# A change to a kernel

A Trainium2 kernel in raw Bass. Each change is traced through the code before it is run; then its result is given, and at the end why.

## The inputs

From the reference program:

~~~python
D_MODEL = 1024
BATCH = 1
SEQ = 1024
DEPTH = 1
DEC_BATCH = 8
DEC_SEQ = 8
PAST_LEN = 4096
PAGE_SIZE = 128
N_HEADS = 8
HEAD_DIM = 64
N_KV_HEADS = 2
GROUP = N_HEADS // N_KV_HEADS
ATTN_DIM = N_HEADS * HEAD_DIM
KV_DIM = N_KV_HEADS * HEAD_DIM
N_IDX_HEADS = 4
IDX_DIM = 64
TOPK_MAX = 256
CONV_DIM = D_MODEL - ATTN_DIM
CONV_WIDTH = 3
MIX_DIM = ATTN_DIM + CONV_DIM
D_FF = 2816
PLE_DIM = 256
ROPE_THETA = 10000.0
RMS_EPS = 1e-6
Q_BLOCK = 128
_SPLITS = (ATTN_DIM, KV_DIM, KV_DIM, N_IDX_HEADS * IDX_DIM, IDX_DIM, N_IDX_HEADS, CONV_DIM, CONV_DIM, CONV_DIM)
PROJ_DIM = ATTN_DIM + 2 * KV_DIM + N_IDX_HEADS * IDX_DIM + IDX_DIM + N_IDX_HEADS + 3 * CONV_DIM
kernel_name = 'hybrid_dsa_shortconv_macaron_step'
_drawn_inputs = setup_inputs
def setup_inputs(seed: int = 0) -> dict:
    key = jax.random.key(seed)
    ks = jax.random.split(key, 32)
    f32 = jnp.float32
    n_pages = PAST_LEN // PAGE_SIZE
    n_pool = (DEC_BATCH * n_pages * 5) // 4
    def nrm(k, shape, scale):
        return jax.random.normal(k, shape, f32) * scale
    def gain(k, shape):
        return 1.0 + 0.05 * jax.random.normal(k, shape, f32)
    page_table = jax.random.permutation(ks[0], n_pool)[:DEC_BATCH * n_pages].reshape(DEC_BATCH, n_pages).astype(jnp.int32)
    return {
        'x_prompt': nrm(ks[1], (BATCH, SEQ, D_MODEL), 1.0),
        'x_sample': nrm(ks[2], (DEC_BATCH, DEC_SEQ, D_MODEL), 1.0),
        'cache_k': nrm(ks[3], (DEPTH, n_pool, PAGE_SIZE, N_KV_HEADS, HEAD_DIM), 1.0),
        'cache_v': nrm(ks[4], (DEPTH, n_pool, PAGE_SIZE, N_KV_HEADS, HEAD_DIM), 1.0),
        'cache_idx_k': nrm(ks[5], (DEPTH, n_pool, PAGE_SIZE, IDX_DIM), 1.0),
        'state_conv': nrm(ks[6], (DEPTH, DEC_BATCH, CONV_WIDTH - 1, CONV_DIM), 1.0),
        'page_table': page_table,
        'p_prompt': nrm(ks[7], (DEPTH, BATCH, SEQ, PLE_DIM), 1.0),
        'p_sample': nrm(ks[8], (DEPTH, DEC_BATCH, DEC_SEQ, PLE_DIM), 1.0),
        'g_ffn1': gain(ks[9], (DEPTH, D_MODEL)),
        'w1_gate': nrm(ks[10], (DEPTH, D_MODEL, D_FF), D_MODEL ** -0.5),
        'w1_up': nrm(ks[11], (DEPTH, D_MODEL, D_FF), D_MODEL ** -0.5),
        'w1_down': nrm(ks[12], (DEPTH, D_FF, D_MODEL), D_FF ** -0.5),
        'g_mix': gain(ks[13], (DEPTH, D_MODEL)),
        'w_in': nrm(ks[14], (DEPTH, D_MODEL, PROJ_DIM), D_MODEL ** -0.5),
        'conv_w': nrm(ks[15], (DEPTH, CONV_WIDTH, CONV_DIM), CONV_WIDTH ** -0.5),
        'w_out': nrm(ks[16], (DEPTH, MIX_DIM, D_MODEL), MIX_DIM ** -0.5),
        'g_ffn2': gain(ks[17], (DEPTH, D_MODEL)),
        'w2_gate': nrm(ks[18], (DEPTH, D_MODEL, D_FF), D_MODEL ** -0.5),
        'w2_up': nrm(ks[19], (DEPTH, D_MODEL, D_FF), D_MODEL ** -0.5),
        'w2_down': nrm(ks[20], (DEPTH, D_FF, D_MODEL), D_FF ** -0.5),
        'g_ple': gain(ks[21], (DEPTH, D_MODEL)),
        'w_ple_gate': nrm(ks[22], (DEPTH, D_MODEL, D_MODEL), D_MODEL ** -0.5),
        'w_ple_proj': nrm(ks[23], (DEPTH, PLE_DIM, D_MODEL), PLE_DIM ** -0.5),
        'g_final': gain(ks[24], (D_MODEL,)),
    }
def setup_inputs(seed=0):
    import zlib
    import numpy as np
    out = dict(_drawn_inputs(seed))
    spreads = {}
    factors = {'g_ffn2': 3.735, 'g_ple': 7.362}
    for name, (base, spread) in spreads.items():
        noise = np.random.default_rng([zlib.crc32(name.encode()), seed]).standard_normal(out[name].shape)
        drawn = base * np.exp(spread * noise) if base else spread * noise
        out[name] = __import__('jax').numpy.asarray(drawn.astype(out[name].dtype))
    for name, factor in factors.items():
        out[name] = (out[name] * factor).astype(out[name].dtype)
    return out
~~~

## The kernel

This version passes the check below. Parts that the changes do not touch are left out, as marked.

~~~python
import numpy as np
import concourse.bass as bass
from concourse import mybir
from contextlib import ExitStack
f32, f32r, bf16, i32 = mybir.dt.float32, mybir.dt.float32r, mybir.dt.bfloat16, mybir.dt.int32
fp16 = mybir.dt.float16
ALU, ACT, AX = mybir.AluOpType, mybir.ActivationFunctionType, mybir.AxisListType
D, FF = 1024, 2816
SEQ, NB, DT = 1024, 8, 8
NS = NB * DT
T = SEQ + NS
KT, FT = D // 128, FF // 128
# ... lines 13 to 23 left out
CHUNKS = ((0, 1), (2,))
# ... lines 25 to 33 left out
K_RING, V_RING = 3, 8
# ... lines 35 to 47 left out
    return [(o, min(step, n - o)) for o in range(0, n, step)]
def idx_pieces(b):
    return even_pieces(128 * (b + 1), 512 if b < 4 else 448)
def qk_pieces(b):
    return even_pieces(128 * (b + 1), 512)
def page_groups(b):
    return [(o, min(4, b + 1 - o)) for o in range(0, b + 1, 4)]
# ... lines 55 to 61 stand in the diff
        at.setdefault(spots[min(len(spots) - 1, k * len(spots) // max(len(groups), 1))], []).extend(g)
    out = []
    for i, e in enumerate(main):
        out.append(e)
        out += at.get(i, [])
    return out
class Plan:
# ... lines 69 to 76 left out
    def product(self, kind, w, c, *key):
        pn = len(self.products)
        self.products.append((kind, w, c, key))
        if w is not None:
            self.first_use.setdefault(w, pn)
            self.last_use[w] = pn
        return [("p", pn, j) for j in range(PARTS[c])][-1 if kind == "pj" else 0:]
    def down(self, f, pair, c, k=None):
        out = []
        for q in range(4):
            out.append(("d", f, pair, c, q))
            if k is not None:
                out += [("sq", k, c, 2 * q), ("sq", k, c, 2 * q + 1)]
        return out
    def one_chunk(self, f):
        out = []
        for j in range(FT):
            out += self.product("gate", self.weight("gu", f, j, 0), 2, f, j)
            if j and j % 2 == 0:
                out += self.down(f, j // 2 - 1, 2)
# ... lines 97 to 113 stand in the diff
            w = self.weight("ring", t)
            for c in CHUNKS[g]:
                out += self.product("in", w, c, t)
        return out
    def out_proj(self, g):
        out = []
        for m in range(N_OUT):
            w = self.weight("ring", N_IN + m)
            for c in CHUNKS[g]:
                out += self.product("out", w, c, m) + [("sq", 2, c, m)]
        return out
    def embeds(self, g, rows):
        out = []
# ... lines 127 to 133 stand in the diff
        return groups if apart else [e for g in groups for e in g]
    def prompt(self, blocks):
        units = [(b, r) for b in blocks for r in range(8)]
        groups = []
        for s in range(len(units) + 2):
            now, one, two = [units[i] if 0 <= i < len(units) else None for i in (s, s - 1, s - 2)]
            qk = [("qk", *now, i) for i in range(len(qk_pieces(now[0])))] if now else []
            tr = [("ptr", *one, i) for i in range(len(page_groups(one[0])))] if one else []
            pv = [("pv", *two)] if two else []
            if s == 0:
                groups += [[("qb", now[0])], [], []]
            elif now and now[1] == 4 and now[0] + 1 in blocks:
                groups.append([("qb", now[0] + 1)])
            for i in range(max(len(qk), len(tr), 1)):
                groups.append(qk[i:i + 1] + (pv if i == 0 else []) + tr[i:i + 1])
        return groups
    def samples(self):
        logits, slot, at = [], {}, {}
        for ch in range(16):
            for i in range(5 if ch % 4 == 3 else 4):
                slot["kq", ch, i] = len(logits)
                logits.append((ch, i))
        piece = lambda k: ("kq", *divmod(k, 4))
        put = lambda s, e: at.setdefault(s, []).append(e)
        for ch in range(16):
            n = 5 if ch % 4 == 3 else 4
            end = slot["kq", ch, n - 1]
# ... lines 161 to 168 stand in the diff
            put(end, (1, ("smax", ch)))
            put(end + 1 + n, (2, ("ov", ch)))
            if ch % 4 == 3:
                put(end + 2, (5, ("vw", ch // 4)))
                put(end + 3, (5, ("vf", ch // 4)))
                put(end + 1 + n, (2.5, ("vo", ch // 4)))
        for k in range(K_RING, 64):
            s = slot[piece(k - K_RING)]
# ... lines 177 to 183 stand in the diff
    def order(self):
        squares = lambda k, c: [[("sq", k, c, m)] for m in range(KT)]
        flat = lambda groups: [e for g in groups for e in g]
        scales = lambda k, c, ms: [("scale", k, c, m) for m in ms]
        second = flat(squares(0, 1))
        ev = [("begin",)] + flat(squares(0, 0)) + [("weights", 0), ("sums", 0, 0), ("diag", 0, 0)] + second[:4] + [("spread", 0, 0)]
        ev += scales(0, 0, range(4)) + second[4:] + scales(0, 0, range(4, KT)) + [("weights", 1)]
        first = self.two_chunks(0, range(FT))
        ev += first[:1] + [("sums", 0, 1), ("diag", 0, 1)] + first[1:2] + [("spread", 0, 1)] + scales(0, 1, range(KT))
        first = first[2:]
        first = weave(first, [[("ga", i)] for i in range(NB * PAGES // 2)], 1, 140)
        ev += weave(first, squares(0, 2) + [[("sums", 0, 2)]], 20, 120)
        ev += self.down(0, PAIRS - 1, 0, 1)
        last = self.down(0, PAIRS - 1, 1, 1)
        ev += last[:6] + [("sums", 1, 0), ("diag", 1, 0)] + last[6:] + [("spread", 1, 0)] + [("scale", 1, 0, m) for m in range(KT)]
        ev += [("spill", 0), ("rtab", 0), ("il", 0), ("il", 1)]
        first = weave(self.in_proj(0), self.norm(1, 1, True), 0, 2)
# ... lines 201 to 209 left out
        first = self.one_chunk(0)
        search = [[("st", j)] for j in range(10, 32)] + [[("sties", i)] for i in range(7)]
        groups = self.samples()
        for i in range(K_RING):
            search[2 + 2 * i] += groups[i]
        search[10] += [("qs",)] + groups[K_RING]
        groups = groups[K_RING + 1:]
        for j in range(32):
            groups[2 + 2 * j].append(("bt", "A", j))
# ... lines 219 to 222 left out
        first = weave(first, groups + units + [[], [("mix", 0)], [("back", 0)]], 45, -2)
        ev += weave(first, search, 2, 44)
        first = self.out_proj(0)
        ev += first[:3] + self.down(0, PAIRS - 1, 2, 1) + [("spill", 1), ("rtab", 1)]
        ev += weave(first[3:], self.norm(1, 2, True), 0, 6)
        first = weave(self.in_proj(1), [[]] + self.norm(2, 0, True) + self.norm(2, 1, True), 0, 20)
# ... lines 229 to 231 left out
        first = self.two_chunks(1, range(FT - 2))
# ... lines 233 to 241 left out
        first = self.two_chunks(1, range(FT - 2, FT))
        ev += weave(first, self.norm(2, 2, True), 0, 8) + self.down(1, PAIRS - 1, 0) + self.down(1, PAIRS - 1, 1)
        first = self.one_chunk(1)
        side = squares(3, 0) + self.norm(3, 0, True) + squares(3, 1) + self.norm(3, 1, True) + [[("pe", 0)], [("pe", 1)]]
        ev += weave(first, side, 16, 90)
        first = self.embeds(0, range(4))
        ev += first[:2] + self.down(1, PAIRS - 1, 2, 3) + weave(first[2:], self.norm(3, 2, True), 0, 6)
# ... lines 249 to 255 stand in the diff
    def with_weights(self, events):
        self.items, self.pos = [], {}
        out, held, loads = [], [], []
        since = [2]
        def due(slot, *name):
            held.append((slot, name))
# ... lines 262 to 272 left out
        for e in events:
            names = [name for _, name in held]
            needed = []
            if e[0] == "p":
                kind, w, c, key = self.products[e[1]]
                needed = [("pp", key[0] // 4)] if kind == "pj" else [("w", w)]
# ... lines 279 to 293 left out
            if self.ends(e):
# ... lines 295 to 297 left out
                if kind == "up" and key[1] == 0 and c:
# ... lines 299 to 312 left out
    def n(self, kind, *key):
        return self.count[kind][key]
    def total(self, kind):
        return len(self.count.get(kind, ()))
    def number(self):
# ... lines 318 to 322 left out
        for e in self.events:
            kind = e[0]
            if self.ends(e):
                name, w, c, key = self.products[e[1]]
                if name == "gate":
# ... lines 328 to 339 left out
                elif name in ("out", "pg", "pj"):
                    add(name, *key, c)
            elif kind == "d":
                for m in (2 * e[4], 2 * e[4] + 1):
                    add("down", *e[1:4], m)
            elif kind == "sq":
                add("sq", *e[1:])
# ... lines 347 to 362 left out
def program(nc, t_in, t_out, x_spill, idx_flat):
# ... lines 364 to 368 left out
    with ctx:
        def at(name, shape, dt, offset):
            return nc.alloc_sbuf_tensor_at(name, shape, dt, offset=16512 + offset)
        def sem(name):
            return ctx.enter_context(nc.semaphore(name))
        XA, XNA, XB, XNB, H, P, FREE = 63488, 81920, 118784, 135168, 167936, 180736, 197120
# ... lines 375 to 408 left out
        xn_hi = [at("xna_hi", [128, KT, WIDTH[0]], f32r, XNA), at("xnb_hi", [128, KT, WIDTH[1]], f32r, XNB)]
        xn_lo = [at("xna_lo", [128, KT, WIDTH[0]], f32r, XNA + 18432), at("xnb_lo", [128, KT, WIDTH[1]], f32r, XNB + 16384)]
        xnf = [at("xna_f", [128, KT, WIDTH[0]], f32, XNA + 18432), at("xnb_f", [128, KT, WIDTH[1]], f32, XNB + 16384)]
# ... lines 412 to 414 left out
        sq = [at(f"sq{s}", [128, 512], f32, FREE + 2048 * s) for s in range(3)]
# ... lines 416 to 418 left out
        iqT = [at("iqT_a", [128, 2, WIDTH[0]], f32, H), at("iqT_b", [128, 2, WIDTH[1]], f32, H + 3584)]
        vT = [at("vT_a", [128, WIDTH[0]], f32, H + 4608), at("vT_b", [128, WIDTH[1]], f32, H + 7680)]
        iwT = [at("iwT_a", [128, WIDTH[0]], f32, H + 4608), at("iwT_b", [128, WIDTH[1]], f32, H + 7680)]
        ikT = at("ikT", [128, SEQ], f32, P)
        kT_hi, kT_lo = at("kT_hi", [128, SEQ], f32r, P + 4096), at("kT_lo", [128, SEQ], f32r, P + 8192)
        V = at("V", [128, 8, 128], f32, P + 12288)
# ... lines 425 to 431 stand in the diff
                  4: at("score4", [128, 640], f32, FREE), 5: at("score5", [128, 768], f32, FREE + 2560),
                  6: at("score6", [128, 896], f32, FREE + 5632), 7: at("score7", [128, 1024], f32, FREE + 9216)}
        S0 = at("S0", [128, HW], f32, FREE)
        s_hits = at("s_hits", [128, HW], bf16, FREE + 8224)
        smask = at("smask", [128, HW], bf16, FREE + 8448)
        s_cands, s_drops, s_extra = at("s_cands", [128, 32], i32, FREE + 12352), at("s_drops", [128, 32], i32, FREE + 12480), at("s_extra", [128, 8], f32, FREE + 12608)
        b_cands, b_drops, b_extra = at("b_cands", [128, 32], i32, FREE + 15360), at("b_drops", [128, 32], i32, FREE + 15488), at("b_extra", [128, 8], f32, FREE + 15616)
        idxp = [at(f"idxp{s}", [128, 4, 512], f32, XNB + 8192 * s) for s in range(2)]
        R = [at(f"R{s}", [128, 2, 512], f32, XNB + 16384 + 4096 * s) for s in range(2)]
        iqbd = at("iqbd", [128, 4, 64], f32, XNB + 24576)
        WT = at("WT", [128, 2, 128], f32, XNB + 25600)
# ... lines 443 to 449 stand in the diff
        equal = [at("equal_a", [128, 512], bf16, XNA + 17152), at("equal_b", [128, 1024], bf16, FREE + 13312)]
        ties = [at("ties_a", [128, 512], fp16, XNA + 18176), at("ties_b", [128, 1024], fp16, XNB + 28928)]
        Sx = [[at(f"Sx_a{s}", [128, 512], f32, XNA + 2048 * s) for s in range(2)], [at(f"Sx_b{s}", [128, 1024], f32, XNB + 4096 * s) for s in range(2)]]
        PT = [[at(f"PT_a{s}", [128, 4, 128], f32, XNA + 4096 + 2048 * s) for s in range(2)],
              [at(f"PT_b{s}", [128, 8, 128], f32, XNB + 8192 + 4096 * s) for s in range(2)]]
        q_at = (XNA + 8192, XNB + 16384)
        qb_hi = [[at(f"qb_hi{g}{s}", [128, 4, 128], f32r, q_at[g] + 4096 * s) for s in range(2)] for g in range(2)]
        qb_lo = [[at(f"qb_lo{g}{s}", [128, 4, 128], f32r, q_at[g] + 4096 * s + 2048) for s in range(2)] for g in range(2)]
        inv = [at("inv_a", [128, 128], f32, XNA + 16384), at("inv_b", [128, 128], f32, XNB + 24576)]
        above = at("above", [128, HW], bf16, XNA + 6144)
        cum = at("cum", [128, HW], fp16, XNA + 10272)
        Sa = [at(f"Sa{s}", [128, 1024 + NS * s], f32, FREE + 4096 * s) for s in range(2)]
        qs_hi, qs_lo, qs_f = [at(name, [128, 4, 192], dt, XNA + o) for name, dt, o in (("qs_hi", f32r, 25088), ("qs_lo", f32r, 28160), ("qs_f", f32, 28160))]
        Oc = at("Oc", [128, 4, 128], f32, XNA + 31232)
        wide = at("wide", [128, 4, 128], f32, XNA + 33280)
        new_f = at("new_f", [128, NB, DT], f32, XNA + 35328)
        mask_new = at("mask_new", [128, NS], bf16, XNA + 35584)
        res = at("res", [128, 128], f32, XNA + 35712)
        diag_s = at("diag_s", [128, 4, 128], f32, XNA + 33280)
        pages = at("pages", [128, 4 * (V_RING + K_RING), 128], f32, XNA)
        k_tile, v_tile = (lambda n: 4 * (V_RING + n % K_RING)), (lambda n: 4 * (n % V_RING))
        slot_of = lambda tile: pages[:, tile:tile + 4, :].rearrange("p (b r) n -> p b (r n)", b=2)
        kv_k = [slot_of(k_tile(s)) for s in range(K_RING)]
        kv_kr = [at(f"kv_kr{s}", [128, 2, 256], f32r, XNA + 16384 + 2048 * s) for s in range(K_RING)]
        kv_v = [slot_of(v_tile(s)) for s in range(V_RING)]
        pe_hi = [[at(f"pe_hi{g}{kt}", [128, WIDTH[g]], f32r, P + (0, 9216)[g] + 4 * WIDTH[g] * kt) for kt in range(2)] for g in range(2)]
        pe_lo_at = ((P + 4608, P + 6912), (P + 13312, FREE + 12544))
# ... lines 477 to 487 left out
        def hits_of(name, j):
            return hits if name != "B1" else early_hits if j < EARLY else late_hits
# ... lines 490 to 511 left out
        kv_loaded = [sem(f"kv_loaded{s}") for s in range(K_RING)]
        K_hi_done, K_ready, s_mm, s_evac, s_step, s_nbias, s_exp = sem("K_hi_done"), sem("K_ready"), sem("s_mm"), sem("s_evac"), sem("s_step"), sem("s_nbias"), sem("s_exp")
# ... lines 514 to 522 left out
        def x_final(eng, k, c, m):
            if k == 0:
                eng.wait_ge(x_loaded[c][m // 4], 16)
            elif k in (1, 3):
                eng.wait_ge(acc_done, n("down", k // 2, PAIRS - 1, c, m))
            elif k == 2:
                eng.wait_ge(wo_added, n("out", m, c))
            else:
                eng.wait_ge(ple_done, n("pj", m, c))
# ... lines 532 to 540 left out
        def _(sp):
# ... lines 542 to 583 left out
            def spill(g):
                for c in CHUNKS[g]:
                    x_final(sp, 1, c, KT - 1)
                dma(x_spill[:, :, BASE[g]:BASE[g] + WIDTH[g]], x[g][:, :, :]).then_inc(x_spilled[g], 16)
            def rope_table(g):
                sp.wait_ge(down_done, n("down", 0, PAIRS - 1, CHUNKS[g][-1], KT - 1))
                dma(rope[g][:, :, :], t_in["rope_tab"][:, :, BASE[g]:BASE[g] + WIDTH[g]]).then_inc(rope_loaded[g], 16)
            def product(pn, half):
                kind, w, c, key = products[pn]
                if kind != "in" or half < PARTS[c] - 1 or c == 0:
                    return
                t, g = key[0], GROUP[c]
                cols = slice(BASE[g], BASE[g] + WIDTH[g])
                first = FIRST[CHUNKS[g][0]]
                if t == T_IK:
                    sp.wait_ge(rope_done, n("rope", t, c))
                    if g == 0:
                        dma(t_out["ik"][:, 0:NS], ik_s[0:64, :]).then_inc(stored, 16)
                    at_ = 128 * BLOCKS[g][0]
                    dma(t_out["ik"][:, BASE[g] + first:BASE[g] + WIDTH[g]], ikT[0:64, at_:at_ + WIDTH[g] - first]).then_inc(stored, 16)
                elif t == T_K:
                    sp.wait_ge(rope_done, n("rope", t, c))
                    dma(t_out["k"][:, cols], tb[2][:, 0:WIDTH[g]]).then_inc(k_stored, 16)
                elif t == T_V:
                    sp.wait_ge(in_act, n("in_act", pn))
                    dma(t_out["v"][:, cols], vT[g][:, :]).then_inc(stored, 16)
                elif t == N_IN - 1 and g == 1:
                    sp.wait_ge(conv_done, total("conv"))
                    dma(t_out["conv"], conv_new[:, :, :]).then_inc(stored, 16)
            def kv_load(k):
# ... lines 614 to 617 left out
                if k >= K_RING:
                    sp.wait_ge(s_mm, n("kq", *divmod(k - K_RING, 4)))
                if k >= V_RING:
                    sp.wait_ge(s_pv, n("vp", *divmod(k - V_RING, 4)))
                for b in range(2):
                    for r in range(2):
                        kt, vt, page = k_tile(k) + 2 * b + r, v_tile(k) + 2 * b + r, numbers[4 * (k % 4) + 2 * b + r]
                        dma(pages[:, vt:kt + 1:kt - vt, :], t_in["vk_pages"][bass.ds(page, 1)].rearrange("o p (a n) -> (o p) a n", a=2)).then_inc(kv_loaded[k % K_RING], 16)
# ... lines 626 to 641 left out
            does = {"begin": begin, "ld": next_load, "ga": gather, "il": index_keys, "spill": spill, "rtab": rope_table, "p": product,
                    "kl": kv_load, "back": back, "pe": embed, "y": result}
# ... lines 644 to 650 left out
        def _(pool):
            g_ = nc.gpsimd
            def begin():
                g_.memset(ones[:, :], 1.0)
                g_.memset(eps[:, :], 1e-6).then_inc(memset_done, 1)
                g_.memset(iqbd[:, :, :], 0.0).then_inc(prep_zero, 1)
            def split(l):
                slot, name = plan.items[l]
                pool.wait_ge(hi_done, l + 1)
                g_.tensor_tensor(lo[slot][:, :, :], raw[l % 2][:, :, :], hi[slot][:, :, :].bitcast(f32), ALU.subtract).then_inc(lo_done, 1)
            def scale(k, c, m):
                if k < 4 and m in POOL_LO:
                    g = GROUP[c]
                    pool.wait_ge(xn_hi_done, n("xn_hi", k, c, m))
                    g_.tensor_tensor(xn_lo[g][:, m, own(c)], xnf[g][:, m, own(c)], xn_hi[g][:, m, own(c)].bitcast(f32), ALU.subtract).then_inc(xn_pool, 1)
            def product(pn, half):
                kind, w, c, key = products[pn]
                if kind != "in" or half < PARTS[c] - 1 or key[0] != T_K:
                    return
                g, (o, k) = GROUP[c], CH[c]
                first, at_ = FIRST[c], PPOS[c]
                pool.wait_ge(k_hi_done, c + 1)
                z = tb[2]
                if c == 0:
                    g_.tensor_tensor(kn_lo[:, :], z[:, 0:NS], kn_hi[:, :].bitcast(f32), ALU.subtract)
                g_.tensor_tensor(kT_lo[:, at_:at_ + k - first], z[:, o + first:o + k], kT_hi[:, at_:at_ + k - first].bitcast(f32), ALU.subtract).then_inc(k_ready, 1)
            def pad(kc):
                if kc == 0:
                    pool.wait_ge(xnf_done, n("scale", 1, 1, KT - 1))
                    g_.memset(S0[0:64, HALF:HW], NEG).then_inc(s0_pad, 1)
            def queries(b):
                g = group(b)
                pool.wait_ge(q_hi_done, n("qb", b))
                g_.tensor_tensor(qb_lo[g][b % 2][:, :, :], attn[g][:, :, lcol(b):lcol(b) + 128], qb_hi[g][b % 2][:, :, :].bitcast(f32), ALU.subtract).then_inc(q_ready, 1)
            def sample_queries():
                pool.wait_ge(prod_done, last_in[0] + 1)
                pool.wait_ge(rope_done, n("rope", T_V - 1, 0))
                g_.memset(qs_f[:, :, :], 0.0).then_inc(qs_step, 1)
                pool.wait_ge(qs_step, 1)
                for gg in range(4):
                    for h in range(2):
                        for b in range(2):
                            src = attn[0][64 * h:64 * h + 64, gg, 0:NS].rearrange("p (q b t) -> p q b t", b=2, t=DT)
                            last = g_.tensor_copy(qs_f[64 * h:64 * h + 64, :, 128 * b + 32 * h + 8 * gg:128 * b + 32 * h + 8 * gg + 8], src[:, :, b, :])
                last.then_inc(qs_step, 1)
                pool.wait_ge(qs_step, 2)
                g_.tensor_copy(qs_hi[:, :, :], qs_f[:, :, :]).then_inc(qs_step, 1)
                pool.wait_ge(qs_step, 3)
                g_.tensor_tensor(qs_lo[:, :, :], qs_f[:, :, :], qs_hi[:, :, :].bitcast(f32), ALU.subtract).then_inc(qs_ready, 1)
            def keys(ch, i):
# ... lines 701 to 707 stand in the diff
                    g_.tensor_tensor(xn_lo[g][:, 4 + j, :], convf[g][:, j, :], xn_hi[g][:, 4 + j, :].bitcast(f32), ALU.subtract).then_inc(mixc_ready, 1)
            def embed(g):
                for kt in range(2):
                    pool.wait_ge(pe_hi_done, 2 * g + kt + 1)
                    last = g_.tensor_tensor(pe_lo[g][kt][:, :], pe_raw[g][kt][:, :], pe_hi[g][kt][:, :].bitcast(f32), ALU.subtract)
                last.then_inc(pe_ready, 1)
            does = {"begin": begin, "sp": split, "scale": scale, "p": product, "sil": pad, "qb": queries, "qs": sample_queries,
                    "ks": keys, "mix": mix, "pe": embed}
# ... lines 716 to 719 left out
        def _(act):
# ... lines 721 to 729 left out
            def split(l):
# ... lines 731 to 735 left out
                elif name[0] == "d":
                    f, g, pair = name[1:4]
                    if pair:
                        act.wait_ge(down_done, n("down", f, pair - 1, CHUNKS[g][-1], KT - 1))
                    elif (f, g) != (0, 0):
                        act.wait_ge(down_done, n("down", *((f, PAIRS - 1, 1) if g else (f - 1, PAIRS - 1, 2)), KT - 1))
                    if pair == 0 and (f, g) in ((0, 1), (1, 0)):
                        side = 0 if f == 0 else 1
                        act.wait_ge(conv_done, n("conv", 3, CHUNKS[side][-1]))
                        act.wait_ge(k_stored, 16 * (side + 1))
                        act.wait_ge(k_ready, CHUNKS[side][-1] + 1)
                else:
                    act.wait_ge(down_done, n("down", 1, PAIRS - 1, 2, KT - 1))
                A(hi[slot][:, :, :], raw[l % 2][:, :, :], ACT.Copy).then_inc(hi_done, 1)
            added_up = [0]
            def square(k, c, m):
# ... lines 752 to 763 left out
                A(sq[(k_ - 1) % 3][:, 0:CH[c][1]], x[g][:, m, own(c)], ACT.Square).then_inc(sq_done, 1)
            def sums(k, c):
                if (k, c) == (0, 2):
                    act.wait_ge(rest_loaded, 80)
                    A(sel[:, :, :].rearrange("p (a b) m -> p a (b m)", a=2), sel_raw[:, :, :], ACT.Copy).then_inc(sel_ready, 1)
# ... lines 769 to 772 left out
            def scale(k, c, m):
                if k < 4:
                    g = GROUP[c]
                    act.wait_ge(xnf_done, n("scale", k, c, m))
                    A(xn_hi[g][:, m, own(c)], xnf[g][:, m, own(c)], ACT.Copy).then_inc(xn_hi_done, 1)
            def product(pn, half):
                kind, w, c, key = products[pn]
                if half < PARTS[c] - 1:
                    return
                g, z = GROUP[c], bank(pn, c)
                if kind == "gate":
                    f, j = key
                    u = n("unit", f, j, c)
                    act.wait_ge(prod_done, pn + 1)
                    if j:
                        act.wait_ge(hmul_done, n("unit", f, j - 1, c))
                    A(silu[g][:, own(c)], z, ACT.Silu).then_inc(silu_done, 1)
                elif kind == "up":
                    f, j = key
                    u = n("unit", f, j, c)
                    act.wait_ge(hmul_done, u)
                    A(h_hi[g][h_at(c, j % 2)], z, ACT.Copy).then_inc(hhi_done, 1)
                elif kind == "pg":
                    m, = key
                    act.wait_ge(prod_done, pn + 1)
                    if m:
                        act.wait_ge(ple_done, n("pj", m - 1, c))
                    A(silu[g][:, own(c)], z, ACT.Sigmoid).then_inc(sig_done, 1)
                elif kind == "in":
                    projected(pn, key[0], c, g, z)
            def projected(pn, t, c, g, z):
                o, k = CH[c]
                if t < T_V:
# ... lines 806 to 809 left out
                    if t == T_IK:
                        for q in range(2):
                            A(zt[64 * q:64 * q + 64, own(c)], z[0:64], ACT.Copy)
                        A(iwT[g][64:96, own(c)], z[64:96], ACT.Copy)
                    for q in range(4):
                        src = (32 * (q ^ 1)) % (64 if t == T_IK else 128)
                        last = A(swp[32 * q:32 * q + 32, own(c)], z[src:src + 32], ACT.Copy)
                    last.then_inc(in_act, 1)
                    if t == T_K:
                        first, at_ = FIRST[c], PPOS[c]
                        act.wait_ge(rope_done, n("rope", t, c))
                        if c == 0:
                            A(kn_hi[:, :], tb[2][:, 0:NS], ACT.Copy)
                        A(kT_hi[:, at_:at_ + k - first], tb[2][:, o + first:o + k], ACT.Copy).then_inc(k_hi_done, 1)
                elif t == T_V:
                    act.wait_ge(prod_done, pn + 1)
                    act.wait_ge(iw_copied, g + 1)
                    A(vT[g][:, own(c)], z, ACT.Copy).then_inc(in_act, 1)
                elif conv_part(t)[1] == 0:
# ... lines 829 to 833 left out
                    A(tb[0][:, own(c)], z, ACT.Copy).then_inc(in_act, 1)
# ... lines 835 to 847 left out
            def sample_scores(kc):
# ... lines 849 to 852 left out
                A(S0[64 * half:64 * half + 64, o:o + k], ps[64 * half:64 * half + 64, 7, 0:k], ACT.Copy).then_inc(si_evac, 1)
# ... lines 854 to 863 left out
            def values(g):
                act.wait_ge(v_t, g + 1)
                A(V[:, 4 * g:4 * g + 4, :].rearrange("p a b -> p (a b)"), ps[:, 5, :], ACT.Copy).then_inc(v_copied, 1)
                if g == 0:
                    A(vn[:, :], ps[0:NS, 7, 0:128], ACT.Copy).then_inc(v_copied, 1)
            def queries(b):
# ... lines 870 to 873 left out
                act.wait_ge(rope_done, n("rope", T_V - 1, CHUNKS[g][-1]))
                if b - 2 in BLOCKS[g]:
                    act.wait_ge(qk_done, n("qk", b - 2, 7, len(qk_pieces(b - 2)) - 1))
                A(qb_hi[g][b % 2][:, :, :], attn[g][:, :, lcol(b):lcol(b) + 128], ACT.Copy).then_inc(q_hi_done, 1)
# ... lines 878 to 884 left out
            def transposed(b, r, i):
                g = group(b)
                o, k = page_groups(b)[i]
                if i == 0:
                    u = n("pv", b, r)
                    act.wait_ge(ri_done, u)
                    wait(act, pv_done, u - 2)
                    A(dg[:, r % 2, :], ident[:, 0, :], ACT.Copy, scale=ri[:, r % 2:r % 2 + 1]).then_inc(dg_done, 1)
                act.wait_ge(tr_done, n("ptr", b, r, i))
                wait(act, pv_done, n("pv", b, r) - 2)
                A(PT[g][r % 2][:, o:o + k, :].rearrange("p a b -> p (a b)"), ps[:, 6, 0:128 * k], ACT.Copy).then_inc(pt_done, 1)
            def keys(ch, i):
# ... lines 897 to 905 stand in the diff
                act.wait_ge(s_nbias, ch + 1)
                A(Sa[ch % 2][:, 0:m], Sa[ch % 2][:, 0:m], ACT.Exp, bias=s_nb[:, p % 2, cc:cc + 1], scale=0.125, accum_out=s_l[:, p % 2, cc:cc + 1]).then_inc(s_exp, 1)
            def sample_transposed(ch, i):
                k = n("vt", ch, i)
                act.wait_ge(s_tr, k)
                wait(act, s_pv, k - 2)
                s = (k - 1) % 2
                if i < 4:
                    A(PTs[s][:, :, :].rearrange("p a b -> p (a b)"), ps[:, 6, 256 * s:256 * s + 256], ACT.Copy).then_inc(s_pt, 1)
                else:
                    A(PTs[s][0:NS, 0, :], ps[0:NS, 6, 256 * s:256 * s + 128], ACT.Copy).then_inc(s_pt, 1)
# ... lines 917 to 919 left out
            def mix(g):
                act.wait_ge(conv_done, n("conv", 3, CHUNKS[g][-1]))
# ... lines 922 to 924 left out
                for j in range(4):
                    A(xn_hi[g][:, j, :], attn[g][:, j, :], ACT.Copy).then_inc(mix_hi, 1)
                    A(xn_hi[g][:, 4 + j, :], convf[g][:, j, :], ACT.Copy).then_inc(mix_hi, 1)
            def embed(g):
                act.wait_ge(pe_loaded[g], 32)
                for kt in range(2):
                    A(pe_hi[g][kt][:, :], pe_raw[g][kt][:, :], ACT.Copy).then_inc(pe_hi_done, 1)
            does = {"begin": begin, "sp": split, "sq": square, "sums": sums, "scale": scale, "p": product, "isc": index_logits, "st": sample_signs, "bt": signs,
                    "sil": sample_logits, "siw": sample_scores, "vtr": values, "qb": queries, "qk": logits, "ptr": transposed,
                    "ks": keys, "smax": weights, "vt": sample_transposed, "vw": shares, "mix": mix, "pe": embed}
# ... lines 935 to 938 left out
        def _(dve):
# ... lines 940 to 947 left out
            def square(k, c, m):
# ... lines 949 to 951 left out
                dve.wait_ge(sq_done, n("sq", k, c, m))
# ... lines 953 to 955 left out
                v.tensor_tensor(so_far if m < KT - 1 else ssq[g][:, own(c)], so_far, sq[(q - 1) % 3][:, 0:CH[c][1]], ALU.add).then_inc(ssq_done, 1)
# ... lines 957 to 967 left out
            def scale(k, c, m):
# ... lines 969 to 972 left out
                if k < 4 and m in DVE_LO:
                    kt = DVE_LO[m]
                    dve.wait_ge(xn_hi_done, n("xn_hi", k, c, kt))
                    v.tensor_tensor(xn_lo[g][:, kt, own(c)], xnf[g][:, kt, own(c)], xn_hi[g][:, kt, own(c)].bitcast(f32), ALU.subtract).then_inc(xn_dve, 1)
            def product(pn, half):
                kind, w, c, key = products[pn]
                if half < PARTS[c] - 1:
                    return
                g, z = GROUP[c], bank(pn, c)
                if kind == "up":
                    f, j = key
                    u = n("unit", f, j, c)
                    dve.wait_ge(silu_done, u)
                    dve.wait_ge(prod_done, pn + 1)
                    v.tensor_tensor(z, silu[g][:, own(c)], z, ALU.mult).then_inc(hmul_done, 1)
                    dve.wait_ge(hhi_done, u)
                    v.tensor_tensor(h_lo[g][h_at(c, j % 2)], z, h_hi[g][h_at(c, j % 2)].bitcast(f32), ALU.subtract).then_inc(h_ready, 1)
                elif kind == "out":
                    m, = key
                    dve.wait_ge(x_back[g][m // 2], 16)
                    dve.wait_ge(prod_done, pn + 1)
                    v.tensor_tensor(x[g][:, m, own(c)], z, x[g][:, m, own(c)], ALU.add).then_inc(wo_added, 1)
                elif kind == "pj":
                    m, = key
                    dve.wait_ge(sig_done, n("pg", m, c))
                    dve.wait_ge(prod_done, pn + 1)
                    v.tensor_tensor(z, silu[g][:, own(c)], z, ALU.mult).then_inc(pmul_done, 1)
                    dve.wait_ge(pmul_done, n("pj", m, c))
                    v.tensor_tensor(x[g][:, m, own(c)], z, x[g][:, m, own(c)], ALU.add).then_inc(ple_done, 1)
                elif kind == "in":
                    if key[0] < T_V:
                        rotate(pn, key[0], c, g, z)
                    elif key[0] >= T_CONV:
                        convolve(pn, *conv_part(key[0]), c, g, z)
            def rotate(pn, t, c, g, z):
# ... lines 1008 to 1012 left out
                if t == T_K + 2:
                    dve.wait_ge(k_ready, CHUNKS[g][-1] + 1)
# ... lines 1015 to 1031 left out
            def convolve(pn, j, part, c, g, z):
# ... lines 1033 to 1050 left out
                first = FIRST[CHUNKS[g][0]]
# ... lines 1052 to 1069 left out
            def add(f, pair, c, q):
                g = GROUP[c]
                for m in (2 * q, 2 * q + 1):
                    i = n("down", f, pair, c, m)
# ... lines 1074 to 1128 left out
            def threshold_bit(name, j):
# ... lines 1130 to 1134 left out
                count(hits, SEARCH[name], cand[:, :].bitcast(f32), ALU.is_ge)
# ... lines 1136 to 1171 left out
            def take_dropped(level, enough, extra):
                up, both = [extra[:, c:c + 1].bitcast(i32) for c in (2, 4)]
                v.tensor_scalar(both, up, level, enough, ALU.bitwise_xor, ALU.bitwise_and)
# ... lines 1175 to 1186 left out
            def places_left(name):
                count(late_hits if name == "B1" else hits, SEARCH[name], cand[:, :].bitcast(f32), ALU.is_gt)
# ... lines 1189 to 1322 left out
            def sample_logits(ch, i):
                q = n("kq", ch, i)
                h = 256 * ((q - 1) % 2)
                k = 256 if i < 4 else NS
                dve.wait_ge(s_mm, q)
# ... lines 1328 to 1330 left out
            def sample_max(ch):
                p, cc = divmod(ch, 4)
                i = 4 if cc == 3 else 3
                dve.wait_ge(s_evac, n("kq", ch, i))
# ... lines 1335 to 1351 left out
            def sample_out(p):
# ... lines 1353 to 1356 left out
                step(v.tensor_reduce(res[:, :], wide[:, :, :].rearrange("p a b -> p b a"), axis=AX.X, op=ALU.add), s_step)
                for b2 in range(2):
                    for h in range(2):
                        rows, cols, tok = slice(64 * h, 64 * h + 64), 64 * b2 + 32 * h, 16 * p + 8 * b2
                        last = v.tensor_copy(attn[0][rows, :, tok:tok + 8], res[rows, cols:cols + 32].rearrange("p (g t) -> p g t", t=DT))
                last.then_inc(s_o, 1)
            def mix(g):
                for j in range(4):
                    dve.wait_ge(mix_hi, 8 * g + 2 * j + 1)
                    v.tensor_tensor(xn_lo[g][:, j, :], attn[g][:, j, :], xn_hi[g][:, j, :].bitcast(f32), ALU.subtract).then_inc(mixa_ready, 1)
            does = {"begin": begin, "sq": square, "sums": sums, "diag": diagonals, "scale": scale, "p": product, "d": add,
                    "iw": head_weights, "prep": prepare, "wm": head_matrix, "isc": index_scores, "bt": threshold_bit,
                    "exact": exact_level, "room": places_left, "ties": number_ties, "pick": choose, "st": sample_bit, "sties": sample_choice, "qk": logits, "ptr": inverse,
                    "pv": attended, "kq": sample_logits, "smax": sample_max, "ov": sample_part, "vw": sample_lowest, "vf": sample_shares, "vo": sample_out, "mix": mix}
# ... lines 1371 to 1374 left out
        def _(pe):
# ... lines 1376 to 1390 left out
            def bank_free(pn):
# ... lines 1392 to 1394 left out
                if kind == "gate":
                    pe.wait_ge(silu_done, n("unit", *key, c))
                elif kind == "up":
# ... lines 1398 to 1406 left out
                elif kind == "pg":
                    pe.wait_ge(sig_done, n("pg", *key, c))
                else:
                    pe.wait_ge(ple_done, n("pj", *key, c))
            def begin():
                pe.wait_ge(memset_done, 1)
            def product(pn, half):
                kind, w, c, key = products[pn]
                g, out = GROUP[c], bank(pn, c)
                if kind == "pj":
                    bank_free(pn)
                    m, = key
                    pe.wait_ge(pe_ready, g + 1)
                    pe.wait_ge(lo_done, plan.pos["pp", m // 4] + 1)
                    for kt in range(2):
                        i = 2 * (m % 4) + kt
                        last = split_mm(out, hi["d", m // 4][:, i, :], lo["d", m // 4][:, i, :], pe_hi[g][kt][:, own(c)], pe_lo[g][kt][:, own(c)], kt == 0, kt == 1)
                    last.then_inc(prod_done, 1)
                    return
                if half == 0:
                    bank_free(pn)
                    if plan.first_use[w] == pn:
                        pe.wait_ge(lo_done, plan.pos["w", w] + 1)
                k = {"gate": 2 * key[0], "up": 2 * key[0], "in": 1, "out": None, "pg": 3}[kind]
                slot = ("w", w % RING)
                step = KT // PARTS[c]
                for kt in range(step * half, step * half + step):
                    if k is not None:
                        normed(k, c, kt)
                    elif (g, kt) not in mixed:
                        mixed.add((g, kt))
                        pe.wait_ge(*((mixa_ready, 4 * g + kt + 1) if kt < 4 else (mixc_ready, 4 * g + kt - 3)))
                    last = split_mm(out, hi[slot][:, kt, :], lo[slot][:, kt, :], xn_hi[g][:, kt, own(c)], xn_lo[g][:, kt, own(c)], kt == 0, kt == KT - 1)
                if half == PARTS[c] - 1:
                    last.then_inc(prod_done, 1)
            def down(f, pair, c, q):
                g = GROUP[c]
                if q == 0:
                    pe.wait_ge(lo_done, plan.pos["d", f, g, pair, 1] + 1)
                    pe.wait_ge(h_ready, n("unit", f, 2 * pair + 1, c))
                    if pair == 0 and (f, c) == (0, 2):
                        pe.wait_ge(si_relu, 18)
                    if pair == 0 and (f, c) == (1, 0):
                        pe.wait_ge(idx_relu, total("isc"))
                for m in (2 * q, 2 * q + 1):
                    i = n("down", f, pair, c, m)
                    wait(pe, acc_done, i - 2)
                    for s in range(2):
                        last = split_mm(ps[:, 3 + (i - 1) % 2, 0:CH[c][1]], hi["d", s][:, m, :], lo["d", s][:, m, :],
                                        h_hi[g][h_at(c, s)], h_lo[g][h_at(c, s)], s == 0, s == 1)
                    last.then_inc(down_done, 1)
# ... lines 1458 to 1480 left out
            def head_weights(g):
                pe.wait_ge(in_act, n("in_act", in_at[T_IK, CHUNKS[g][-1]]))
                pe.wait_ge(consts_loaded, 32)
                if g:
                    pe.wait_ge(s_evac, total("kq"))
# ... lines 1486 to 1494 left out
            def index_logits(b, h, i):
# ... lines 1496 to 1499 left out
                if h == 0 and i == 0 and b in (2, 4):
                    pe.wait_ge(acc_done, n("down", 0, PAIRS - 1, CHUNKS[g][-1], KT - 1))
                    pe.wait_ge(rope_done, n("rope", T_IK, CHUNKS[g][-1]))
# ... lines 1503 to 1527 left out
            def values(g):
                pe.wait_ge(in_act, n("in_act", in_at[T_V, CHUNKS[g][-1]]))
# ... lines 1530 to 1539 left out
            def logits(b, r, i):
                g, (rows, tile) = group(b), q_rows(r)
                o, k = qk_pieces(b)[i]
                if r == 0 and i == 0:
                    pe.wait_ge(q_ready, n("qb", b))
                    pe.wait_ge(k_ready, CHUNKS[g][-1] + 1)
                    pe.wait_ge(v_copied, g + 2)
                    if b == 0:
                        pe.wait_ge(s_evac, total("kq"))
# ... lines 1549 to 1578 left out
            def sample_qk(ch, i):
                (p, cc), q = divmod(ch, 4), n("kq", ch, i)
# ... lines 1581 to 1583 left out
                    pe.wait_ge(smask_ready, 1)
                    pe.wait_ge(sel_ready, 1)
                    pe.wait_ge(v_copied, 2)
                wait(pe, s_evac, q - 1)
                k = 256 if i < 4 else NS
                out = ps[:, 5, h:h + k]
                for b in range(2):
# ... lines 1591 to 1597 stand in the diff
                half = cc // 2 if i < 4 else 1
                rows = slice(64 * half, 64 * half + 64)
                o = 1024 * (cc % 2) + 256 * i
                mask = smask[rows, o:o + 256] if i < 4 else mask_new[rows, :]
                mm(out, sel[rows, 2 * p:2 * p + 2, :], mask, start=False, stop=True).then_inc(s_mm, 1)
            def sample_transposes(ch, i):
                k = n("vt", ch, i)
# ... lines 1605 to 1614 left out
            def sample_values(ch, i):
                k = n("vp", ch, i)
                s = (k - 1) % 2
                end = 4 if ch % 4 == 3 else 3
# ... lines 1619 to 1626 left out
                for j in range(2):
                    for b in range(2):
                        last = mm(ps[:, 7, 64 * b:64 * b + 64], kv_v[(4 * ch + i) % V_RING][:, b, 128 * j:128 * j + 128], PTs[s][:, j, 64 * b:64 * b + 64],
                                  start=i == 0 and j == 0 and b == 0, stop=i == end and j == 1 and b == 1, skip_group_check=True)
# ... lines 1631 to 1641 left out
            does = {"begin": begin, "p": product, "d": down, "sums": sums, "spread": spread, "iw": head_weights, "wm": head_matrix,
                    "isc": index_logits, "sil": sample_logits, "siw": sample_scores, "vtr": values, "qk": logits, "ptr": transposes,
                    "pv": attend, "kq": sample_qk, "vt": sample_transposes, "vp": sample_values, "vo": sample_spread}
# ... lines 1645 to 1647 left out
def kernel(**inputs):
# ... lines 1649 to 1657 left out
    q0, k0, v0, iq0, ik0, iw0, cb0, cc0, ch0, end = np.cumsum([0, 512, 128, 128, 256, 64, 4, 512, 512, 512])
# ... lines 1659 to 1709 left out
    res = run_bass_kernel_spmd(nc, [{"in_" + k: a for k, a in arrays.items()}], core_ids=[0]).results[0]
    y = res["out_y"].transpose(2, 1, 0).reshape(T, D)
    k, v, ik = (res["out_" + n].T for n in ("k", "v", "ik"))
    conv = res["out_conv"]
# ... lines 1714 to 1718 left out
~~~

## The check

Each version is built for the chip and then run in the instruction-level simulator with its race detector on. The run must end, and the outputs must be finite and agree with the reference within bounds. A version can fail by a data race, a semaphore race, a deadlock, NaN or inf, wrong values, a read of memory that it has not written, or a refusal by the build. The simulator fills memory that was never written with NaN and refuses most reads of bytes that still belong to an earlier tile. The race detector takes semaphore waits and drains, with what follows from them, as order. Queue order serves between TensorE's matmuls and transposes, except in the row-tile case below; on another engine it does not order a compute instruction's write after an earlier compute instruction's read, whatever the distance. It also counts as data races, when nothing orders them, two engines on one PSUM bank and 32-partition quadrant, reads included; two matmuls from different row tiles of one tiling mode into one bank and quadrant; and two Pool instructions in which different Q7 cores both read or both write the same 16 partitions, the cores being counted from each operand's start partition. A wait on an engine's compute instruction covers its earlier compute instructions. Most reads of SBUF or PSUM bytes last written under another tensor's name are refused, padding included.

## Change 1, to the kernel above

~~~diff
--- before.py
+++ after.py
@@ -55,7 +55,7 @@
 def conv_part(t):
     return divmod(t - T_CONV, 3)
 def weave(main, groups, first=0, last=None):
-    near = lambda i: any(e[0] == "d" for e in main[i + 1:i + 3])
+    near = lambda i: False
     spots = [i for i, e in enumerate(main) if e[0] == "p" and not near(i)][first:last]
     at = {}
     for k, g in enumerate(groups):
@@ -97,17 +97,18 @@
             out += self.product("up", self.weight("gu", f, j, 1), 2, f, j)
         return out
     def two_chunks(self, f, units):
-        out = []
+        out, downs = [], []
         for j in units:
             w = [self.weight("gu", f, j, a) for a in range(2)]
             for c in CHUNKS[0]:
-                out += self.product("gate", w[0], c, f, j)
-                out += self.product("up", w[1], c, f, j)
+                for e in self.product("gate", w[0], c, f, j) + self.product("up", w[1], c, f, j):
+                    out += downs[:1] + [e]
+                    downs = downs[1:]
                 if c == 0 and j and j % 2 == 0:
-                    out += self.down(f, j // 2 - 1, 1)
+                    downs = self.down(f, j // 2 - 1, 1)
                 if c == 1 and j % 2 == 1 and j < FT - 1:
-                    out += self.down(f, j // 2, 0)
-        return out
+                    downs = self.down(f, j // 2, 0)
+        return out + downs
     def in_proj(self, g):
         out = []
         for t in range(N_IN):
@@ -127,7 +128,9 @@
         for m in rows:
             w = self.weight("ring", N_IN + N_OUT + m)
             for c in CHUNKS[g]:
-                out += self.product("pg", w, c, m) + self.product("pj", None, c, m) + [("sq", 4, c, m)]
+                out += self.product("pg", w, c, m)
+            for c in CHUNKS[g]:
+                out += self.product("pj", None, c, m) + [("sq", 4, c, m)]
         return out
     def norm(self, k, c, apart=False):
         groups = [[("sums", k, c)], [("diag", k, c)], [("spread", k, c)] + [("scale", k, c, m) for m in range(4)], [("scale", k, c, m) for m in range(4, KT)]]
@@ -161,8 +164,8 @@
             for i in range(n):
                 s = slot["kq", ch, i]
                 put(s, (0, ("kq", ch, i)))
-                if i < 4 and (ch, i) != (15, 3):
-                    put(s, (-1, ("ks", *divmod(4 * ch + i + 1, 4))))
+                if i < 4 and 4 * ch + i < 62:
+                    put(s, (4, ("ks", *divmod(4 * ch + i + 2, 4))))
                 put(end + 1 + i, (3, ("vt", ch, i)))
                 put(end + 2 + i, (1, ("vp", ch, i)))
                 slot["vp", ch, i] = end + 2 + i
@@ -177,7 +180,7 @@
             if k >= V_RING:
                 s = max(s, slot[("vp", *divmod(k - V_RING, 4))])
             put(s, (5, ("kl", k)))
-        groups = [[("kl", k)] for k in range(K_RING)] + [[("ks", 0, 0)]]
+        groups = [[("kl", k)] for k in range(K_RING)] + [[("ks", 0, 0), ("ks", 0, 1)]]
         for s in range(max(at) + 1):
             groups.append([e for rank, e in sorted(at.get(s, []), key=lambda a: a[0])])
         return groups
@@ -249,7 +252,7 @@
         ev += self.embeds(1, range(N_PLE))
         first = self.embeds(0, range(4, N_PLE))
         first = weave(first, self.norm(4, 2, True) + [[("y", 2)]], 0, 7)
-        end = len(first) - 4
+        end = len(first) - 2
         ev += first[:end] + [("sums", 4, 0), ("diag", 4, 0)] + first[end:] + [("spread", 4, 0)]
         ev += [("scale", 4, 0, m) for m in range(KT)] + [("y", 0)] + self.norm(4, 1) + [("y", 1)]
         return ev
@@ -425,7 +428,7 @@
         vn = at("vn", [NS, 128], f32, P + 14336)
         kn_hi, kn_lo = at("kn_hi", [128, NS], f32r, P + 14848), at("kn_lo", [128, NS], f32r, P + 15104)
         ik_s = at("ik_s", [128, NS], f32, P + 15360)
-        K_hi = [at("K_hi0", [128, 2, 256], f32r, P + 2048), at("K_hi1", [128, 2, 256], f32r, P + 10240)]
+        K_hi = [at("K_hi0", [128, 2, 256], f32r, P + 2048), at("K_hi1", [128, 2, 256], f32r, P + 10240), at("K_hi2", [128, 2, 256], f32r, XNA + 22528)]
         PTs = [at(f"PTs{s}", [128, 2, 128], f32, P + 6144 + 1024 * s) for s in range(2)]
         scores = {0: at("score0", [128, 128], f32, FREE + 12640), 1: at("score1", [128, 256], f32, FREE + 13152),
                   2: at("score2", [128, 384], f32, FREE + 14176), 3: at("score3", [128, 512], f32, H + 10752),
@@ -443,7 +446,7 @@
         Wm = at("Wm", [128, 2, 64], f32, XNB + 26624)
         ikn = at("ikn", [128, 4, DT], f32, XNB + 27136)
         rl = [at("rl_a", [128, 2, 512], f32, XNB + 27264), at("rl_b", [128, 2, 448], f32, H)]
-        hits = {2: at("hits2", [128, 384], bf16, XNA + 22528), 3: at("hits3", [128, 512], bf16, XNA + 23296),
+        hits = {2: at("hits2", [128, 384], bf16, 4704), 3: at("hits3", [128, 512], bf16, 4704),
                 6: at("hits6", [128, 896], bf16, XNB + 25088), 7: at("hits7", [128, 1024], bf16, XNB + 26880)}
         early_hits = {4: at("hits4_early", [128, 640], bf16, H), 5: at("hits5_early", [128, 768], bf16, H + 1280)}
         late_hits = {4: at("hits4_late", [128, 640], bf16, XNB + 25088), 5: at("hits5_late", [128, 768], bf16, XNB + 26368)}
@@ -701,7 +704,7 @@
                 k = n("ks", ch, i)
                 s = (k - 1) % K_RING
                 pool.wait_ge(K_hi_done, k)
-                g_.tensor_tensor(kv_kr[s][:, :, :], kv_k[s], K_hi[(k - 1) % 2][:, :, :].bitcast(f32), ALU.subtract).then_inc(K_ready, 1)
+                g_.tensor_tensor(kv_kr[s][:, :, :], kv_k[s], K_hi[(k - 1) % K_RING][:, :, :].bitcast(f32), ALU.subtract).then_inc(K_ready, 1)
             def mix(g):
                 for j in range(4):
                     pool.wait_ge(mix_hi, 8 * g + 2 * j + 2)
@@ -897,9 +900,9 @@
                 k = n("ks", ch, i)
                 s = (k - 1) % K_RING
                 act.wait_ge(kv_loaded[s], 64 * ((k - 1) // K_RING + 1))
-                if k > 2:
-                    act.wait_ge(s_mm, n("kq", *divmod(k - 3, 4)))
-                A(K_hi[(k - 1) % 2][:, :, :], kv_k[s], ACT.Copy).then_inc(K_hi_done, 1)
+                if k > K_RING:
+                    act.wait_ge(s_mm, n("kq", *divmod(k - 1 - K_RING, 4)))
+                A(K_hi[(k - 1) % K_RING][:, :, :], kv_k[s], ACT.Copy).then_inc(K_hi_done, 1)
             def weights(ch):
                 p, cc = divmod(ch, 4)
                 m = 1024 + (NS if cc == 3 else 0)
@@ -1591,7 +1594,7 @@
                     if i < 4:
                         j = n("ks", ch, i)
                         pe.wait_ge(K_ready, j)
-                        k_hi, k_lo = K_hi[(j - 1) % 2][:, b, :], kv_kr[(j - 1) % K_RING][:, b, :]
+                        k_hi, k_lo = K_hi[(j - 1) % K_RING][:, b, :], kv_kr[(j - 1) % K_RING][:, b, :]
                     else:
                         k_hi, k_lo = kn_hi[:, :], kn_lo[:, :]
                     split_mm(out, qs_hi[:, p, 64 * b:64 * b + 128], qs_lo[:, p, 64 * b:64 * b + 128], k_hi, k_lo, b == 0, False)
~~~

### Trace

1. The hunks, in order.
- `weave`: `near` is always False, so side groups may follow any "p" event, even just before a "d".
- `two_chunks`: the four "d" events of a pair are dealt one before each following product event. This touches `h_hi`/`h_lo`, `h_ready`, `down_done`, `acc_done`, banks 3 and 4.
- `embeds`: for each m, the "pg" of all of a group's chunks come first, then their "pj". This touches `silu[g][:, own(c)]`, `sig_done`, `ple_done`, product numbers and `bank(pn, c)`.
- `samples`: "ks" runs two pieces ahead, with rank 4; `("ks", 0, 1)` joins the prologue.
- `order`: `end = len(first) - 2`, which moves `sums`/`diag` of (4, 0).
- `K_hi2` is added at `XNA + 22528`.
- `hits2` and `hits3` move to one shared offset, 4704.
- Pool `keys`, ACT `keys`, PE `sample_qk`: the `K_hi` index becomes `% K_RING`; the ACT wait on `s_mm` moves back one piece.

2. What order does `two_chunks` now give? Each product yields `PARTS[c]` events; `PARTS` is defined in lines left out. Four "d" events exist per pair when `k` is None.
- After j=1, c=1: `downs = down(f, 0, 0)`. These are dealt during j=2, c=0 (gate and up).
- After j=2, c=0: `downs = down(f, 0, 1)`, dealt during j=2, c=1.
- After j=3, c=1: `down(f, 1, 0)`, and so on.
The assignment replaces `downs`. If gate plus up gave fewer than four events, "d" events of c=0 would be dropped. With `PARTS` 2, exactly four are dealt. The value is not printed; no verdict rests on it.

3. Does the new interleave expose `h_hi`/`h_lo`? PE `down(f, pair, c, q)` reads `h_hi[g][h_at(c, s)]` and `h_lo[g][h_at(c, s)]` for s = 0 and 1, on every q. The writers are ACT `A(h_hi[g][h_at(c, j % 2)], z, ACT.Copy)` after `act.wait_ge(hmul_done, u)`, and DVE `h_lo` after `hhi_done`. `hmul_done` follows `dve.wait_ge(prod_done, pn + 1)` for the up product. So the write is ordered after every PE instruction up to the last matmul of up(j, c). With `PARTS[0]` = 2 the sequence at j=2, c=0 is d0, gate half 0, d1, gate half 1, d2, up half 0, d3, up half 1. `last.then_inc(prod_done, 1)` fires on up half 1, after d3. The Trainium skill, "TensorE: Matmul & The Clock Gate", states that matmuls complete in program order. So all reads of pair 0, c=0, precede the overwrite of slot 0. At j=2, c=1 the pattern is the same for `h_at(1, 0)`. For the last call, `range(FT - 2, FT)`: `down(1, 9, 0)` is flushed by `return out + downs` at the end of the earlier call, and `down(1, 9, 1)` is dealt during j=20, c=1. Both land before their overwrite, so this closes.

4. Can the interleave block? `down` at q=0 waits `h_ready` of unit (2·pair+1, c). That unit's ACT and DVE work sits at earlier events. `wait(pe, acc_done, i - 2)` needs DVE `add` of the previous "d", also earlier. ACT `split` waits `down_done` for pair−1; its placement is made by `with_weights`, whose deciding lines are left out. All printed waits point backwards in one global event order. The same holds for `weave` with `near` removed: it only changes positions, and counters come from `number()`.

5. `embeds`: the order for m is now pg(m,0), pg(m,1), pj(m,0), sq, pj(m,1), sq. ACT writes `silu[g][:, own(c)]` after `ple_done >= n("pj", m - 1, c)`, which follows the DVE read of that region. The two chunks use disjoint `own(c)`. `bank_free` waits `sig_done` or `ple_done` of the bank's previous user by kind; `bank` itself is left out. No printed hazard. With `end = len(first) - 2`, the tail is `pj(7,1)`, `sq(4,1,7)`, so `sq(4,0,7)` precedes `sums(4,0)`, as needed.

6. The `K_hi` ring. "ks" for 0-based piece P has `k = P+1`, and slot `P % 3`. ACT waits `s_mm >= n("kq", P-3)` for `k > 3`, the last PE reader of that slot. For P=3: `divmod(0, 4)`, kq(0,0). For P=63: kq(15,0). The Pool reader of the old content is covered too: PE waited `K_ready >= j` before that kq. `kv_kr[s]` is written by Pool after `K_hi_done >= k`, which follows the same wait. Count: the prologue gives P=0, 1; the loop gives P=2..63; total 64. Closed.

7. Is ks(P) placed after kl(P)? ks(P) sits at the slot of kq(P−2). kl(P) sits at `max(slot kq(P-3), slot vp(P-8))` with rank 5. Slots: pieces 0..3 at 0..3, `end` of ch 0 is 3, vp(0,i) at 5+i. For P=8: kl at max(5, 5)=5, ks at 6. For ch 3: `end` = 16, vp(3,0) at 18. P=20: kq(17) at slot 18, kl at 18, ks at slot of kq(18) = 19. P=23: vp(3,3) at 21, kq(20) at 21, ks at 22. The load always comes first, so no cycle forms here.

8. `K_hi2` bytes: 2·256·4 = 2048, so XNA+22528 to XNA+24576. `kv_kr2` ends at 16384+3·2048 = 22528; `pages` holds 44·512 = 22528 bytes; `qs_hi` starts at 25088. No overlap with live sample buffers. The first write is ks(2), with `k = 3`, so it has no `s_mm` wait, only `kv_loaded[2]`. Earlier users of these bytes are `xn_lo[0]`/`xnf[0]` (XNA+18432 onward). The last readers of these bytes before that are the group-0 "in" products. ACT `projected` waits `prod_done` for some of these earlier on its own queue, and these bytes formerly held `hits2` in the same phase. The exact covering wait is in left-out lines. It is written under its own name before Pool and PE read it. `mix(0)` later rewrites those bytes on ACT; its waits are partly left out, but `kv_kr` and `qs` lie in the same range and need the same cover.

9. `hits2` and `hits3` now alias: 768 and 1024 bytes from offset 4704. Before, they were disjoint (22528 and 23296). They are written by `count(hits, SEARCH[name], ...)` in `threshold_bit` and `places_left` on DVE, and `signs` on ACT handles the same "bt" events. `index_logits` treats `b in (2, 4)` as group starts, and `hits` has keys 2 and 3 together, so search "A" covers blocks 2 and 3 in one event. Each `("bt", "A", j)` therefore writes both tensors into overlapping bytes. Is there a wait between the two writes? The body of `count` and of `signs` is left out. If one block goes to ACT and the other to DVE, the writes are on two engines with no reason for a wait between them. If both are on DVE, they are back-to-back writes; the check grants queue order only to TensorE, and no added line supplies a semaphore. The diff adds no wait for the alias. The owner of offset 4704 (below `XA` = 63488, in the left-out allocations) is also unseen. If `hits` is ever read back, the read would meet the other name's bytes.

10. Weighing. Steps 3, 5, 6 and 7 close on printed lines. Step 8 leans on unseen waits but stays in a range already shared in that phase. Step 9 is the one place where two formerly disjoint outputs of the same event are made to overlap with no new ordering. The first overlapping write comes at `("bt", "A", 0)`, before any read-back fault could arise. It passes only if a wait or an explicit drain already lies between the two writes or same-engine writes are accepted. The forecast is a data race on the bytes at 4704, with a pass as the main alternative.

Verdict before the run: it fails with a data race (chance of passing: 42 in 100).

### Result

The version failed with a data race.

~~~text
RaceCondition: Single-core race (core 0)
WRITE(hits3_156) without proper synchronization with prior op WRITE(hits2_155) which is DVE instruction #790, but this WRITE is only synchronized with DVE instructions through #789.
Prior Instruction I-11395 : DVE TensorScalarPtr out=[dt.bfloat16@hits2_155_set:[[384, 128], [1, 384]], dt.float32@small_61_set+36:[[64, 128], [1, 1]]] in=[dt.float32@score2_130_set:[[384, 128], [1, 384]], dt.float32@small_i_62_set:[[9, 128], [1, 1]]] op0=AluOpType.is_ge reverse0=False op1=AluOpType.add reverse1=False apply_transpose=False is_tensor_scalar_addr=False is_scalar_tensor_tensor=False is_tensor_tensor_scan=False negate_second_output=False 
Current Instruction I-11396 : DVE TensorScalarPtr out=[dt.bfloat16@hits3_156_set:[[512, 128], [1, 512]], dt.float32@small_61_set+37:[[64, 128], [1, 1]]] in=[dt.float32@score3_131_set:[[512, 128], [1, 512]], dt.float32@small_i_62_set+1:[[9, 128], [1, 1]]] op0=AluOpType.is_ge reverse0=False op1=AluOpType.add reverse1=False apply_transpose=False is_tensor_scalar_addr=False is_scalar_tensor_tensor=False is_tensor_tensor_scan=False negate_second_output=False 
~~~

## Trying a fix

Step 9 found it: I-11395 writes `hits2` and I-11396 writes `hits3`, both DVE, both from 4704, and the second is synchronized only through #789, not #790. Disjoint bytes are needed; 768 bytes lie between the printed end of `ik_s` and the end of `V`.

~~~diff
--- before.py
+++ after.py
@@ -447,5 +447,5 @@
         ikn = at("ikn", [128, 4, DT], f32, XNB + 27136)
         rl = [at("rl_a", [128, 2, 512], f32, XNB + 27264), at("rl_b", [128, 2, 448], f32, H)]
-        hits = {2: at("hits2", [128, 384], bf16, 4704), 3: at("hits3", [128, 512], bf16, 4704),
+        hits = {2: at("hits2", [128, 384], bf16, P + 15616), 3: at("hits3", [128, 512], bf16, 4704),
                 6: at("hits6", [128, 896], bf16, XNB + 25088), 7: at("hits7", [128, 1024], bf16, XNB + 26880)}
         early_hits = {4: at("hits4_early", [128, 640], bf16, H), 5: at("hits5_early", [128, 768], bf16, H + 1280)}
~~~

`hits2` takes P + 15616 to P + 16384, after `ik_s` and before `FREE`; `hits3` keeps its 1024 bytes at 4704. The reported pair then shares no byte. `values(1)` rewrites the tail of `V` much later, after DVE work that ACT likely waits for. The risks are an unseen tensor at either place, and a fault in the `K_hi2` ring or the new weave that this race hid. A pass is somewhat likelier than not. Chance of passing: 66 in 100.

The patched version passed the check.

The run confirms that disjoint bytes end the reported race, and it shows no further fault in the `K_hi2` ring or the new weave; no run tested those hunks alone. The patched version was not run on a chip. The patch cures the fault by address, adds no wait and gives up no part of the change. A wait between the two writes would also have ordered them, so disjoint bytes were one cure and not the only one. That `P + 15616` was free rested partly on left-out allocations, and that `values(1)` writes there only after the use of `hits2` rested on left-out waits; the pass shows no conflict there.

## Why change 1 failed

The deciding rule comes from the message: two DVE writes to the same bytes need a wait or an explicit drain between them. Before the change, disjoint ranges after `XNA + 22528` protected the pair.

Harm on a chip is unsettled. The Trainium skill, "PSUM — Partial Sum Buffer", calls the VectorE queue strict FIFO; its "VectorE: DVE Perf Modes" measures a read after a write as unsafe. No printed line reads `hits` back, so harm is unlikely, but `count` and other DVE bodies that could read it are left out. If nothing reads it, both versions compute the same values and the patch only ends the report.

The trace in hindsight. Step 9 decided it, and its point about the alias of `hits2` and `hits3` holds. One statement in step 8 is false, though the verdict does not rest on it: ACT's `mix` writes `xn_hi[0]`, which starts at `XNA` and ends before `xn_lo[0]` at `XNA + 18432`. The bytes of `K_hi2` lie in `xn_lo[0]`, and DVE's `mix` rewrites them. The result settles step 9's open doubts: both writes are on DVE, no wait lies between them, and the checker refuses a DVE write after a DVE write to the same bytes with no wait or explicit drain between them. The patched version keeps `K_hi2` at `XNA + 22528` and `hits3` at 4704, so the check finds no fault in step 8's unseen waits or in that offset's unseen owner. Steps 2, 3, 4, 5, 8 and 9 rested on left-out lines (`PARTS`, `with_weights`, `bank`, `count`, `signs`, waits and allocations). Step 10's `("bt", "A", 0)` is likely; the message names no trip.

To carry over. When a change moves scratch outputs to make room for a new buffer, check whether two of them now share bytes and whether a wait orders their writes. Two DVE writes to shared bytes with nothing but queue order between them fail this check.
